# A change to a kernel

A Trainium2 kernel in Tile for eight cores. Each change is traced through the code before it is run; then its result is given, and at the end why.

## The inputs

From the reference program:

~~~python
D_MODEL = 1024
BATCH = 1
SEQ = 1024
DEPTH = 1
ATTN_HEADS = 8
HEAD_DIM = 64
KV_GROUPS = 2
HEADS_PER_GROUP = ATTN_HEADS // KV_GROUPS
ATTN_DIM = ATTN_HEADS * HEAD_DIM
KV_DIM = KV_GROUPS * HEAD_DIM
N_NSA_BRANCHES = 3
CMP_BLOCK = 32
CMP_STRIDE = 16
CMP_HIDDEN = 2 * HEAD_DIM
SLC_BLOCK = 64
N_SELECT = 16
WINDOW = 512
Q_BLOCK = 64
FORCE_BONUS = 1000.0
RWKV_HEADS = 8
RWKV_HEAD_DIM = 64
RWKV_DIM = RWKV_HEADS * RWKV_HEAD_DIM
W_LORA = 64
A_LORA = 64
G_LORA = 128
RWKV_MIX_DIM = 3 * RWKV_DIM + W_LORA + A_LORA + G_LORA
N_BRANCHES = 2
D_FF = 4 * D_MODEL
NSA_DIM = ATTN_DIM + 6 * KV_DIM + N_NSA_BRANCHES * ATTN_HEADS
PROJ_DIM = NSA_DIM + RWKV_MIX_DIM + N_BRANCHES * D_MODEL
RMS_EPS = 1e-6
GN_EPS = 64e-5
NEG_INF = -1e30
kernel_name = "nsa_rwkv7_gated_hybrid"
~~~

The reference program's inputs, by name, type and shape, before any split over the cores:

~~~text
x: bfloat16 [1, 1024, 1024]
mix_norm: bfloat16 [1, 1024]
w_in: bfloat16 [1, 1024, 5144]
q_gain: bfloat16 [1, 64]
k_gain: bfloat16 [1, 3, 64]
cmp_pos: bfloat16 [1, 2, 32, 64]
cmp_w1: bfloat16 [1, 2, 2048, 128]
cmp_w2: bfloat16 [1, 2, 128, 64]
w_attn_branch: bfloat16 [1, 512, 1024]
tok_mix: bfloat16 [1, 1792]
w0: bfloat16 [1, 512]
w_lora_up: bfloat16 [1, 64, 512]
a0: bfloat16 [1, 512]
a_lora_up: bfloat16 [1, 64, 512]
g_lora_up: bfloat16 [1, 128, 512]
k_k: bfloat16 [1, 512]
k_a: bfloat16 [1, 512]
r_k: bfloat16 [1, 8, 64]
ln_x_w: bfloat16 [1, 512]
ln_x_b: bfloat16 [1, 512]
w_rwkv_branch: bfloat16 [1, 512, 1024]
w_out: bfloat16 [1, 1024, 1024]
ffn_norm: bfloat16 [1, 1024]
w_ffn_up: bfloat16 [1, 1024, 4096]
w_ffn_down: bfloat16 [1, 4096, 1024]
~~~

## The kernel

This version passes the check below. Parts that the changes do not touch are left out, as marked.

~~~python
import contextlib
import math
import ml_dtypes
import numpy as np
import concourse.bass as bass
from concourse import mybir
ALL = ("core_a", "core_b", "hbm")
F32 = mybir.dt.float32
BF16 = mybir.dt.bfloat16
F16 = mybir.dt.float16
ACT = mybir.ActivationFunctionType
ALU = mybir.AluOpType
AX = mybir.AxisListType
GROUP = [list(range(8))]
NEG = -1.0e30
DECAY = math.exp(-0.5)
SMALL_M = -1.0e7
def input_shard_spec():
    return {
        "x": (None, ALL, None),
        "w_lora_up": (None, None, ALL),
        "a_lora_up": (None, None, ALL),
# ... lines 23 to 31 left out
def _constants():
# ... lines 33 to 68 left out
    off, o = {}, 0
    for k in names:
        off[k] = (o, c[k].shape[1])
        o += c[k].shape[1]
    return np.concatenate([c[k] for k in names], 1).astype(ml_dtypes.bfloat16), off
def kernel(tc, ins, outs):
    nc = tc.nc
    out = outs[0]
    PE, V, A, G, SY = nc.tensor, nc.vector, nc.scalar, nc.gpsimd, nc.sync
    def mm(o, l, r, start=True, stop=True):
        return PE.matmul(o, lhsT=l, rhs=r, start=start, stop=stop, skip_group_check=True)
    pid = nc.partition_id()
    cdata, coff = _constants()
    ctab = nc.inline_tensor(cdata, name="ctab")
    st = contextlib.ExitStack()
    with st:
        cp = st.enter_context(tc.tile_pool(name="cp", bufs=1))
        bg = st.enter_context(tc.tile_pool(name="bg", bufs=4))
        ps2 = st.enter_context(tc.tile_pool(name="ps2", bufs=4, space=bass.MemoryType.PSUM))
        ps1 = st.enter_context(tc.tile_pool(name="ps1", bufs=3, space=bass.MemoryType.PSUM))
        pso = st.enter_context(tc.tile_pool(name="pso", bufs=1, space=bass.MemoryType.PSUM))
        wks = contextlib.ExitStack()
        wk = wks.enter_context(tc.tile_pool(name="wk", bufs=1))
        def PO(shape, dt=F32):
            return pso.tile(shape, dt, tag="po", name="po")
        NOSYNC = mybir.DependencyInfo(mybir.DependencyClass.NoSync, mybir.DependencyReason.DATA)
        tabs = [[], []]
        def tab(n, inst):
            if n:
                for e in tabs[0]:
                    tc.add_manual_dep(inst.ins, e.ins.name, NOSYNC, reason="table order")
            else:
                tabs[0].append(inst)
            return inst
        def P1(shape, dt=F32):
            return ps1.tile(shape, dt, tag="p1", name="p1")
        def P2(shape, dt=F32):
            return ps2.tile(shape, dt, tag="p2", name="p2")
        def T(name, shape, dt, pool=None):
            return (pool or cp).tile(shape, dt, name=name)
        A.preload_act_table_set("abs_reciprocal_sqrt_and_small")
        w_in = ins["w_in"][0]
        ph1 = contextlib.ExitStack()
        phL = contextlib.ExitStack()
        pL = phL.enter_context(tc.tile_pool(name="phL", bufs=1, side="right"))
        p1p = ph1.enter_context(tc.tile_pool(name="ph1", bufs=1))
        xo = T("xo", [128, 1024], BF16)
        SY.dma_start(out=xo[:], in_=ins["x"][0])
        mnb = T("mnb", [128, 8], BF16)
        A.dma_start(out=mnb[:], in_=ins["mix_norm"][0].rearrange("(k p) -> p k", p=128))
        cst = T("cst", [128, cdata.shape[1]], BF16)
        A.dma_start(out=cst[:, 0:256], in_=ctab[:, 0:256])
        lw = T("lw", [128, 64], BF16)
        A.dma_start(out=lw[0:64, :], in_=ins["w_lora_up"][0])
        A.dma_start(out=lw[64:128, :], in_=ins["a_lora_up"][0])
        lg = T("lg", [128, 64], BF16)
        A.dma_start(out=lg[:], in_=ins["g_lora_up"][0])
        def C(k):
            o, n = coff[k]
            return cst[:, o:o + n]
        mkt = T("mkt", [1, 8], F32)
        marks = []
        SYNC = mybir.DependencyInfo(mybir.DependencyClass.Sync, mybir.DependencyReason.DATA)
        def mark():
            trig = [i for i in nc.cur_bb.bb.instructions if "HostgenTrigger" in type(i).__name__ or "HostgenTrigger" in str(i)][-1]
            with tc.issue_after(trig):
                m = G.memset(mkt[:, len(marks):len(marks) + 1], 0.0)
            marks.append(m)
        def hold(dma):
            tc.add_manual_dep(dma.ins, marks[-1].ins.name, SYNC, reason="after the exchange")
        wv = w_in.rearrange("(kt p) c -> p kt c", p=128)
        wL = p1p.tile([128, 8, 256], BF16, name="wL", tag="wL")
        SY.dma_start(out=wL[:], in_=wv[:, :, 2840:3096])
        wR = p1p.tile([128, 8, 256], BF16, name="wR", tag="wR")
        for j in (1, 0, 2):
            SY.dma_start(out=wR[:, :, 64 * j:64 * j + 64], in_=wv[:, :, bass.ds(pid * 64 + 1304 + 512 * j, 64)])
        SY.dma_start(out=wR[:, :, 192:256], in_=wv[:, :, bass.ds(pid * 64, 64)])
        def col(ap):
            return ap.rearrange("(p o) -> p o", o=1)
        lo64 = slice(0, 64)
        NV = 40
        vb = T("vb", [128, NV], BF16)
        vf = T("vf", [128, NV], F32)
        w2 = T("w2", [128, 2, 64], BF16)
        pos = T("pos", [32, 2, 64], BF16)
        rows = T("rows", [128, 3, 64], BF16)
        mnf = T("mnf", [128, 8], F32)
        epst = T("epst", [128, 4], F32)
        V.memset(epst[:, 0:1], 1e-6)
        V.memset(epst[:, 1:2], -0.5)
        V.memset(epst[:, 2:3], 8.0 * math.log(2.0))
        V.tensor_copy(out=mnf[:], in_=mnb[:])
        q3 = [T("q%d" % b, [128, 1024], F16) for b in range(3)]
        ksT = T("ksT", [128, 1024], F16)
        kwT = T("kwT", [128, 1024], F16)
        kcT = T("kcT", [128, 64], F16)
        mu = ins["tok_mix"][0]
        SY.dma_start(out=vb[lo64, 22:24], in_=ins["k_gain"][0, 1:3].rearrange("a c -> c a"))
        SY.dma_start(out=vb[64:128, 21:22], in_=col(ins["q_gain"][0]))
        SY.dma_start(out=vb[lo64, 16:19], in_=mu[0:1536].rearrange("(j c) -> c j", c=512)[bass.ds(pid * 64, 64), :])
        def vec(j, r=slice(0, 128)):
            return vf[r, j:j + 1]
        def rsqrt(o, i):
            G.tensor_tensor(out=o, in0=i, in1=epst[0:i.shape[0], 1:2].to_broadcast(list(i.shape)), op=ALU.pow)
        zt = T("zt", [128, 128], BF16)
        id2 = T("id2", [128, 128], BF16)
        identh = T("identh", [128, 128], F16)
        V.tensor_copy(out=identh[:], in_=C("ident"))
        onesh = T("onesh", [128, 128], F16)
        ssq = T("ssq", [128, 2], F32)
        scr = p1p.tile([128, 1024], BF16, name="scr", tag="scr")
        A.activation(scr[:], xo[:], ACT.Square, accum_out=ssq[:, 0:1])
        ssq_ = tab(0, A.activation(ssq[:, 1:2], ssq[:, 0:1], ACT.Abs_reciprocal_sqrt, scale=1.0 / 1024, bias=epst[:, 0:1]))
        with tc.issue_after(ssq_.ins):
            ld = A.dma_start
            ld(out=vb[:, 19:21], in_=mu[1536:1792].rearrange("(k p) -> p k", p=128))
            for j, k in enumerate(["w0", "a0", "k_k", "k_a"]):
                ld(out=vb[lo64, 24 + j:25 + j], in_=col(ins[k][0]))
            ld(out=vb[lo64, 28:29], in_=col(ins["r_k"][0].flatten()))
        dg = T("dg", [128, 128], F16, p1p)
        V.tensor_scalar(out=dg[:], in0=C("ident"), scalar1=ssq[:, 1:2], scalar2=None, op0=ALU.mult)
        uo = [T("uo%d" % h, [128, 4, 128], F16, p1p) for h in range(2)]
        wKV = p1p.tile([128, 8, 768], BF16, name="wKV", tag="wKV")
        sqk_ = T("sqk_", [128, 256], F16, p1p)
        rsk = T("rsk", [128, 256], F32, p1p)
        gk = T("gk", [128, 2, 3, 128], F16, pL)
        lo_ = T("lo_", [128, 2, 128], F16, p1p)
        kvR = T("kvR", [128, 8, 2, 3, 128], F16, pL)
        w1 = T("w1", [128, 2, 16, 128], BF16, pL)
        wG = T("wG", [128, 8, 260], BF16, pL)
        uT = [pL.tile([128, 8, 4, 128], F16, name="uT%d" % h, tag="uT%d" % h) for h in range(2)]
        for h in range(2):
            pt = P1([128, 4, 128])
            for k in range(4):
                mm(pt[:, k, :], xo[:, (4 * h + k) * 128:(4 * h + k + 1) * 128], dg[:])
            uo_ = V.tensor_tensor(out=uo[h][:], in0=pt[:], in1=mnf[:, 4 * h:4 * h + 4].unsqueeze(2).to_broadcast([128, 4, 128]), op=ALU.mult)
            with tc.collective(replica_groups=GROUP, shared_outs=[uT[h][:]], sems=1, stream="u%d" % h) as cc:
                (rv,) = cc.sems
                cc.remote_dma_broadcast_einops(uT[h][:], uo[h][:], remote_sem=rv, repeat="R p k t -> S p R k t")
                cc.wait_inc(rv, 16, acquire=[uT[h][:]])
        with tc.issue_after(uo_.ins):
            gv = nc.vector.partition_id() // 4
            gvt = T("gvt", [1, 1], F32)
            V.tensor_copy(out=gvt[:], in_=epst[0:1, bass.ds(gv, 1)])
            V.tensor_copy(out=onesh[:], in_=C("blockones"))
            V.memset(zt[:], 0.0)
# ... lines 215 to 234 left out
        with tc.issue_after(uo_.ins):
# ... lines 236 to 240 left out
            V.tensor_copy(out=vf[:, 22:24], in_=vb[:, 22:24])
            V.tensor_scalar(out=vf[:, 29:34], in0=vb[:, 16:21], scalar1=-1.0, scalar2=1.0, op0=ALU.mult, op1=ALU.add)
            V.tensor_scalar(out=vf[:, 34:36], in0=vb[:, 24:26], scalar1=0.5, scalar2=None, op0=ALU.mult)
            V.tensor_scalar(out=vf[:, 36:37], in0=vb[:, 27:28], scalar1=0.5, scalar2=None, op0=ALU.mult)
            V.tensor_scalar(out=vf[:, 37:38], in0=vb[:, 27:28], scalar1=-0.5, scalar2=1.0, op0=ALU.mult, op1=ALU.add)
            V.tensor_scalar(out=vf[64:128, 38:39], in0=vb[64:128, 21:22], scalar1=0.125, scalar2=None, op0=ALU.mult)
        hold(SY.dma_start(out=wKV[:], in_=wv[:, :, 512:1280]))
# ... lines 248 to 264 left out
        def proj(c0):
            p = [P2([128, 512]) for _ in range(2)]
            for kh in range(2):
                for h in range(2):
                    for kt in range(4 * kh, 4 * kh + 4):
                        mm(p[h][:], wR[:, kt, c0:c0 + 128],
                           uT[kh][:, 4 * h:4 * h + 4, kt % 4, :], kt == 0, kt == 7)
            return p
# ... lines 273 to 276 left out
        def mixup(j, nm):
            s = psh[nm]
            G.memset(s[0:64, 0:2], 0.0)
            V.tensor_copy(out=s[64:128, 1:2], in_=s[0:64, 513:514])
            m = T("m_" + nm, [128, 512], F16, wk)
            V.tensor_scalar(out=m[:], in0=s[:, 2:514], scalar1=vec(29 + j), scalar2=None, op0=ALU.mult)
            V.scalar_tensor_tensor(out=m[:], in0=s[:, 1:513], scalar=vec(16 + j), in1=m[:], op0=ALU.mult, op1=ALU.add)
            mix[nm] = m
        p0 = proj(0)
        def evac(nm, p, r):
            for h in range(2):
                A.activation(psh[nm][64 * h:64 * h + 64, 2:514], p[h][r, :], ACT.Copy)
        evac("k", p0, slice(64, 128))
        mixup(1, "k")
        sq = T("sqk", [128, 512], BF16, wk)
        A.activation(sq[:], mix["k"][:], ACT.Square, scale=vec(26))
        pk = P1([128, 512])
        mm(pk[:], C("blockones"), sq[:])
        rn = T("rn", [128, 512], F32, wk)
        V.tensor_scalar(out=rn[:], in0=pk[:], scalar1=1e-24, scalar2=None, op0=ALU.max)
        tab(0, A.activation(rn[:], rn[:], ACT.Abs_reciprocal_sqrt))
        lm = []
        def lomix(j):
            m = wk.tile([128, 1024], F16, name="ml%d" % j, tag="ml%d" % j)
            V.tensor_scalar(out=m[:], in0=lor[:, j, 2:1026], scalar1=vec(32 + j), scalar2=None, op0=ALU.mult)
            V.scalar_tensor_tensor(out=m[:], in0=lor[:, j, 1:1025], scalar=vec(19 + j), in1=m[:], op0=ALU.mult, op1=ALU.add)
            lm.append(m)
        lomix(0)
        p = proj(128)
# ... lines 306 to 311 left out
        sq = p1p.tile([128, 1024], F16, name="sqq", tag="scr")
        for h in range(2):
            A.activation(sq[rq, 512 * h:512 * h + 512], p[h][rq, :], ACT.Square, scale=0.125)
        rs_t = p1p.tile([128, 1024], F32, name="rs_t", tag="wL")
        for h in range(2):
            pm = P1([128, 512])
            mm(pm[rq, :], onesh[rq, rq], sq[rq, 512 * h:512 * h + 512])
            tab(0, A.activation(rs_t[rq, 512 * h:512 * h + 512], pm[rq, :], ACT.Abs_reciprocal_sqrt, bias=epst[rq, 0:1]))
        A.activation(sqk_[:], pk4[:, 0:2].rearrange("p g t -> p (g t)"), ACT.Square, scale=0.125)
        pm = P1([128, 256])
        mm(pm[:], onesh[:], sqk_[:])
        tab(0, A.activation(rsk[:], pm[:], ACT.Abs_reciprocal_sqrt, bias=epst[:, 0:1]))
        pvv = P1([128, 2, 2, 64])
        for kt in range(8):
            mm(pvv[:], uo[kt // 4][:, kt % 4, :], w5[:, kt, 1:3, 1, :, :], kt == 0, kt == 7)
        tab(1, A.activation(lm[0][0:64, :], lm[0][0:64, :], ACT.Tanh))
        za, aa = T("zw", [128, 512], F32, wk), T("za", [128, 512], F16, wk)
        for j, dst in enumerate((za, aa)):
            pz = P1([128, 512])
            r = slice(64 * j, 64 * j + 64)
            for h in range(2):
                mm(pz[64 * h:64 * h + 64, :], lw[r, :], lm[0][r, 512 * h:512 * h + 512])
            tab(1, A.activation(dst[:], pz[:], ACT.Tanh, scale=0.5, bias=vec(34 + j)))
        for a_ in range(2):
            ra = slice(64 * a_, 64 * a_ + 64)
# ... lines 337 to 352 left out
        kvP = [wk.tile([128, 1024], F16, name="kvP%d" % c, tag="ml0" if c else "kvP") for c in range(2)]
# ... lines 354 to 356 left out
        def sel_first():
            return V.tensor_copy(out=t8(ksT[0:64, :]), in_=own(slice(0, 64), 0))
        def sel_rest():
            l = [V.tensor_copy(out=t8(kwT[0:64, :]), in_=own(slice(64, 128), 0))]
            for c in range(2):
                a, b = slice(64 * c, 64 * c + 64), slice(64 - 64 * c, 128 - 64 * c)
                l.append(V.tensor_copy(out=t8(kvP[c][a, :]), in_=own(a, 1)))
                l.append(V.tensor_copy(out=kvP[c][b, 0:1008], in_=kvP[c][a, 16:1024]))
            l.append(V.tensor_copy(out=vt[:, :, :, 0:64], in_=own(slice(0, 128), 2).rearrange("p r (a c) -> p r a c", a=2)))
            return l
        ldc = wk.tile([128, 4, 129], F32, name="ldc", tag="d1")
        V.memset(ldc[:, :, 0:1], 0.0)
        v3 = lambda t: t[:].rearrange("p (a b) -> p a b", a=4)
        f2 = lambda t: t[:].rearrange("p a b -> p (a b)")
        V.tensor_scalar(out=ldc[:, :, 1:129], in0=v3(za), scalar1=-0.5 * DECAY, scalar2=-0.5 * DECAY, op0=ALU.mult, op1=ALU.add)
        cm = wk.tile([128, 4, 129], F32, name="cm", tag="d0")
        V.memset(cm[:], 1.0)
        V.memset(cm[:, :, 0:1], 0.0)
        L = wk.tile([128, 4, 129], F32, name="L", tag="d2")
        anc_s = V.tensor_tensor_scan(out=f2(L), data0=f2(cm), data1=f2(ldc), initial=0.0, op0=ALU.mult, op1=ALU.add)
        lmid = T("lmid", [128, 4, 1], F32, wk)
        V.tensor_copy(out=lmid[:], in_=L[:, :, 64:65])
        V.tensor_tensor(out=L[:], in0=L[:], in1=lmid[:].to_broadcast([128, 4, 129]), op=ALU.subtract)
        Ep, En = wk.tile([128, 4, 129], F32, name="Ep", tag="d0"), wk.tile([128, 4, 129], F32, name="En", tag="d1")[:, :, 0:128]
        tab(1, A.activation(Ep[:], L[:], ACT.Exp))
        tab(1, A.activation(En, L[:, :, 1:129], ACT.Exp, scale=-1.0))
        lomix(1)
        for h in range(2):
# ... lines 385 to 392 left out
        V.tensor_copy(out=lm2[:, 0:3], in_=lmid[:, 1:4, 0])
        V.tensor_copy(out=lm2[0:64, 3:4], in_=lmid[64:128, 0, :])
        V.tensor_tensor(out=fc[:], in0=lm2[:], in1=L[:, :, 128], op=ALU.add)
        anc_a = tab(1, A.activation(fc[:], fc[:], ACT.Exp))
        gts = T("gts", [128, 8, 3], F32)
        sgs = T("sgs", [128, 8, 2, 128], F16, pL)
        def gate(b):
            for h in range(2):
                hs4 = slice(4 * h, 4 * h + 4)
                p = P2([128, 4, 128])
                for kt in range(8):
                    mm(p[:], wG[:, kt, 128 * b:128 * b + 128], uT[kt // 4][:, hs4, kt % 4, :], kt == 0, kt == 7)
                sg_ = tab(1, A.activation(sgs[:, hs4, b, :], p[:], ACT.Tanh, scale=0.5))
                tc.add_manual_dep(sg_.ins, anc_a.ins.name, NOSYNC, reason="decay first")
        gate(0)
        gate(1)
        pt = PO([128, 8, 3])
        for i in range(8):
            for kt in range(8):
                mm(pt[:, i, :], uT[kt // 4][:, i, kt % 4, :], wG[:, kt, 256:259], kt == 0, kt == 7)
        tab(1, A.activation(gts[:], pt[:], ACT.Tanh, scale=0.5))
        sg = T("sg", [128, 8, 2, 128], F16)
        with tc.collective(replica_groups=GROUP, shared_outs=[sg[:]], sems=1, stream="g") as cc:
            (rv,) = cc.sems
            cc.remote_dma_broadcast_einops(sg[:], sgs[:], remote_sem=rv, rearrange="R p S b t -> S p R b t")
            cc.wait_inc(rv, 16, acquire=[sg[:]])
        mark()
        tail = False
        def wload(src, pool=None):
            t_ = (pool or bg).tile([128, 8, 1024], BF16, tag="big", name="big")
            d_ = SY.dma_start(out=t_[:], in_=src)
            if tail or pool is None:
                hold(d_)
            if tail:
                tc.add_manual_dep(d_.ins, m_b.ins.name, SYNC, reason="after the exchange")
            return t_
        kt8 = lambda ap: ap.rearrange("(kt p) c -> p kt c", p=128)
        wab = bg.tile([128, 8, 1024], BF16, tag="big", name="big")
        hold(SY.dma_start(out=wab[:, 0:4, :], in_=kt8(ins["w_attn_branch"][0])))
        hold(SY.dma_start(out=wab[:, 4:8, :], in_=kt8(ins["w_rwkv_branch"][0])))
        wo = wload(kt8(ins["w_out"][0]))
        up_src = lambda j: kt8(ins["w_ffn_up"][0])[:, :, 1024 * j:1024 * j + 1024]
        dn_src = lambda j: kt8(ins["w_ffn_down"][0][1024 * j:1024 * j + 1024, :])
        wup = [wload(up_src(j)) for j in range(2)]
        tab(1, A.activation(lm[1][:], lm[1][:], ACT.Tanh, scale=0.5))
        V.tensor_scalar(out=lm[1][:], in0=lm[1][:], scalar1=0.5, scalar2=0.5, op0=ALU.mult, op1=ALU.add)
        gT = T("gT", [128, 8, 64], F16, wk)
        pg = P1([128, 8, 64])
        for i in range(8):
            mm(pg[:, i, :], lm[1][:, i * 128:(i + 1) * 128], lg[:])
        A.activation(gT[:], pg[:], ACT.Copy)
        ph1.close()
        ph2 = contextlib.ExitStack()
        rk = ph2.enter_context(tc.tile_pool(name="rk", bufs=1, reuse_waits="tile"))
        pha = contextlib.ExitStack()
        ident = C("ident")
        def R(name, shape, dt):
            return rk.tile(shape, dt, name=name)
        rec = [T("rec%d" % b, [128, 8, 64], BF16) for b in range(2)]
        def a2a(dst, src, stream):
            with tc.collective(replica_groups=GROUP, shared_outs=[dst[:]], sems=1, stream=stream) as cc:
                (rv,) = cc.sems
                inc = cc.remote_dma_broadcast_einops(dst[:], src[:], remote_sem=rv, rearrange="R p S f -> S p R f")
                cc.wait_inc(rv, 16, acquire=[dst[:]])
        yTs = {}
        def branch_t(b, pool):
            pt = pool([128, 4, 128], BF16)
            rv = rec[b][:].rearrange("p a b -> p (a b)")
            for k in range(4):
                tr = PE.transpose(pt[:, k, :], rv[:, 128 * k:128 * k + 128], ident)
            yT = T("yT%d" % b, [128, 4, 128], BF16)
            yTs[b] = yT
            return tr, V.tensor_copy(out=yT[:], in_=pt[:])
        def branch(b, pool):
            yT = yTs[b]
            w = 4 if b else 2
            for m0 in range(0, 8, w):
                p = pool([128, w, 128])
# ... lines 471 to 474 left out
                if b:
                    V.scalar_tensor_tensor(out=mg1[:, ms, :], in0=sg[:, ms, 1, :], scalar=1.0, in1=p[:], op0=ALU.add, op1=ALU.mult)
                else:
                    mg0 = tl.tile([128, 2, 128], BF16, name="mg0", tag="mg0", bufs=2)
                    V.scalar_tensor_tensor(out=mg0[:], in0=sg[:, ms, 0, :], scalar=1.0, in1=p[:], op0=ALU.add, op1=ALU.mult)
                    V.tensor_tensor(out=mT[:, ms, :], in0=mg0[:], in1=mg1[:, ms, :], op=ALU.add)
            return last
        kk = rn
        V.scalar_tensor_tensor(out=kk[:], in0=mix["k"][:], scalar=vec(26), in1=rn[:], op0=ALU.mult, op1=ALU.mult)
        km = R("km", [128, 512], F16)
        sa = R("sa", [128, 512], F32)
        V.tensor_scalar(out=km[:], in0=aa[:], scalar1=vec(36), scalar2=vec(37), op0=ALU.mult, op1=ALU.add)
        V.tensor_tensor(out=km[:], in0=km[:], in1=mix["k"][:], op=ALU.mult)
        AR = R("AR", [128, 4, 2, 128], BF16)
        V.scalar_tensor_tensor(out=sa[:], in0=aa[:], scalar=1.0, in1=kk[:], op0=ALU.add, op1=ALU.mult)
        V.scalar_tensor_tensor(out=AR[:, :, 0, :], in0=v3(kk), scalar=-1.0, in1=Ep[:, :, 0:128], op0=ALU.mult, op1=ALU.mult)
        Bt = R("Bt", [128, 4, 128], BF16)
        V.scalar_tensor_tensor(out=Bt[:], in0=v3(sa), scalar=0.5, in1=En, op0=ALU.mult, op1=ALU.mult)
        V.tensor_tensor(out=AR[:, :, 1, :], in0=v3(mix["r"]), in1=Ep[:, :, 1:129], op=ALU.mult)
# ... lines 494 to 499 left out
        G.tensor_scalar(out=rr[:], in0=mix["r"][:], scalar1=vec(28), scalar2=None, op0=ALU.mult)
        G.tensor_tensor(out=f2(rkb), in0=km[:], in1=rr[:], op=ALU.mult)
        kvs = [sel_first()]
        amask = C("amask").rearrange("p (a b) -> p a b", a=2)
        AM = R("AM", [128, 8, 4, 128], BF16)
        lev = C("levels").rearrange("p (l t) -> p l t", l=6)
        X = rk.tile([128, 8, 128], F16, name="X")
        XT = rk.tile([128, 8, 128], F16, name="XT")
        tb = lambda ap, n: ap.unsqueeze(1).to_broadcast([128, n, ap.shape[-1]])
        def y1():
            t_ = rk.tile([128, 8, 128], F16, name="Y1", tag="Y1", bufs=2)
            G.memset(t_[:], 0.0)
            return t_
        Y1s = [y1(), y1()]
        amask2 = C("amask").unsqueeze(1).to_broadcast([128, 2, 256])
        def apair(W, g):
            ps = [P2([128, 2, 256]) for h in range(2)]
            for j in range(2):
                for h in range(2):
                    r = slice(64 * h, 64 * h + 64)
                    mm(ps[h][:, j, :], W[r, 2 * g + j, :], AR[r, 2 * g + j, :, :].rearrange("p a b -> p (a b)"))
            return ps
        def apart(t, g, h, a):
            return t[:, 4 * g:4 * g + 4].rearrange("p (j h) a b -> p h j (a b)", h=2)[:, h, :, 128 * a:128 * a + 256]
        for g in range(2):
            gs = slice(4 * g, 4 * g + 4)
            pas = apair(Bt, g)
            for h in range(2):
                am_ = V.tensor_tensor(out=apart(AM, g, h, 0), in0=pas[h][:], in1=amask2, op=ALU.mult)
                for k_ in kvs:
                    tc.add_manual_dep(am_.ins, k_.ins.name, NOSYNC, reason="keys first")
        xs = []
        for g in range(2):
            gs = slice(4 * g, 4 * g + 4)
            V.tensor_tensor(out=XT[:, gs], in0=AM[:, gs, 0, :], in1=tb(C("level0"), 4), op=ALU.mult)
            xs.append(V.tensor_tensor(out=XT[:, gs], in0=XT[:, gs], in1=tb(identh[:], 4), op=ALU.add))
            px = P1([128, 4, 128], F16)
            for c in range(4):
                PE.transpose(px[:, c, :], XT[:, 4 * g + c, :], identh[:])
            xs.append(A.activation(X[:, gs], px[:], ACT.Copy))
        NLs = [pL.tile([128, 4, 8, 128], BF16, name="NLa", tag="uT0"), pL.tile([128, 2, 8, 128], BF16, name="NLb", tag="uT1")]
        NL = lambda l, c: NLs[l // 5][:, (l - 1) % 4, c, :]
        nls = []
        for l in range(1, 7):
            for g in range(2):
                gs = slice(4 * g, 4 * g + 4)
                nl_ = V.tensor_tensor(out=NL(l, gs), in0=AM[:, gs, 0, :], in1=tb(lev[:, l - 1, :], 4), op=ALU.mult)
                if l == 1:
                    xs.append(nl_)
        for i_ in sel_rest():
            for e in xs:
                tc.add_manual_dep(i_.ins, e.ins.name, NOSYNC, reason="chunk matrices first")
# ... lines 552 to 558 left out
        def level(l):
            b = 1 << l
            Y1 = Y1s[l - 1] if l < 3 else y1()
            half = lambda t, c, o: t[:, c, :].rearrange("p (n e b) -> p n e b", e=2, b=b)[:, :, o, :]
            halves = lambda t, gs, o: t[:, gs, :].rearrange("p c (n e b) -> p (c n) e b", e=2, b=b)[:, :, o, :]
            pk_ = lambda p: p.rearrange("p c (n b) -> p (c n) b", b=b)
            pc_ = lambda p, c: p[:, c, :].rearrange("p (n b) -> p n b", b=b)
            for g in range(2):
# ... lines 567 to 582 left out
                if l < 6:
                    A.activation(halves(X, gs, 0), pk_(p2), ACT.Copy)
                newts.append(newt)
        newts = []
        level(1)
        vb16 = R("vb16", [128, 512], BF16)
        G.tensor_copy(out=vb16[:], in_=mix["v"][:])
        TM = {}
        for nm, src in (("K", lambda j: Kt[:, j, :]), ("B", lambda j: Bt[:, j, :]),
# ... lines 592 to 596 left out
            if nm == "A":
                TM["AAV"] = R("AAV", [128, 8, 2, 64], BF16)
                V.tensor_copy(out=TM["AAV"][:, :, 0, :], in_=pv)
            else:
                TM[nm] = R("tm" + nm, [128, 8, 64], BF16)
                A.activation(TM[nm][:], pv, ACT.Copy)
        AAV = TM["AAV"]
# ... lines 604 to 612 left out
        V.tensor_copy(out=bon[:], in_=pb[:])
# ... lines 614 to 620 left out
        GH = R("GH", [128, 8, 2, 64], BF16)
        for g in range(2):
# ... lines 623 to 626 left out
            if g:
                A.activation(gho, ghi, ACT.Copy)
            else:
                V.tensor_copy(out=gho, in_=ghi)
        pQ, pP, pR = P1([128, 4, 64]), P1([128, 4, 64]), P1([128, 4, 128])
        cr = lambda m: (slice(64 * (m % 2), 64 * (m % 2) + 64), m // 2)
        ct = lambda c: (slice(64 * (c // 4), 64 * (c // 4) + 64), c % 4)
        for c in range(8):
            r, j = cr(c)
            mm(pQ[r, j, :], TM["K"][:, c, :], TM["Vc"][:, c, :], True, False)
            mm(pQ[r, j, :], TM["B"][:, c, :], GH[:, c, 1, :], False, True)
        mm(pP[:], ident, C("eye64").unsqueeze(1).to_broadcast([128, 4, 64]), True, False)
        for c in range(8):
            r, j = cr(c)
# ... lines 641 to 645 left out
        fQ = R("fQ", [128, 4, 64], F32)
        V.tensor_tensor(out=fQ[:], in0=pQ[:], in1=fc[:].unsqueeze(2).to_broadcast([128, 4, 64]), op=ALU.mult)
        PT = R("PT", [128, 4, 64], BF16)
        A.activation(PT[:], pP[:], ACT.Copy)
        RG = R("RG", [128, 4, 128], BF16)
        A.activation(RG[:], pR[:], ACT.Copy)
        bc = lambda t, n=8: t.unsqueeze(2).to_broadcast([128, n, 64])
        row8 = lambda k: rows[:, k, :].unsqueeze(1).to_broadcast([128, 8, 64])
        wg = R("wg", [128, 8, 64], F16)
        G.tensor_tensor(out=wg[:], in0=gT[:], in1=row8(1), op=ALU.mult)
        bv = wk.tile([128, 8, 64], F32, name="bv", tag="d2")
        th = lambda t: t.rearrange("p (j h) f -> p h j f", h=2)
        G.tensor_tensor(out=bv[:].rearrange("p (h j) f -> p h j f", h=2), in0=th(TM["V"][:]), in1=th(bc(bon[:])), op=ALU.mult)
        G.tensor_tensor(out=bv[:], in0=bv[:], in1=row8(2), op=ALU.add)
        G.tensor_tensor(out=bv[:], in0=bv[:], in1=gT[:], op=ALU.mult)
        yc = wk.tile([128, 8, 64], F32, name="yc", tag="d0")
        ysq = wk.tile([128, 8, 64], F32, name="ysq", tag="d1")
        var = R("var", [128, 8], F32)
        ybb = R("ybb", [128, 8, 64], BF16)
        def out_half(h):
            r = slice(64 * h, 64 * h + 64)
            py = P1([128, 4, 64])
            for j in range(4):
                m = 2 * j + h
                mm(py[:, j, :], AM[:, m, 1, :], GH[:, m, 1, :], True, False)
                mm(py[:, j, :], AM[:, m, 3, :], TM["Vc"][:, m, :], False, m == 0)
                if m:
                    mm(py[:, j, :], RG[r, j, :], Z[r, j, :], False, True)
            g = slice(4 * h, 4 * h + 4)
            A.activation(ysq[:, g], py[:], ACT.Square)
            V.tensor_tensor(out=yc[:, g], in0=py[:], in1=wg[:, g], op=ALU.mult)
            V.tensor_reduce(out=var[:, g], in_=ysq[:, g], axis=AX.X, op=ALU.add)
            V.tensor_scalar(out=var[:, g], in0=var[:, g], scalar1=1.0 / 64, scalar2=64e-5, op0=ALU.mult, op1=ALU.add)
            rsqrt(var[:, g], var[:, g])
            V.tensor_tensor(out=yc[:, g], in0=yc[:, g], in1=bc(var[:, g], 4), op=ALU.mult)
            V.tensor_tensor(out=ybb[:, g], in0=yc[:, g], in1=bv[:, g], op=ALU.add)
        Z = R("Z", [128, 4, 64], BF16)
        G.memset(Z[0:64, 0, :], 0.0)
        for c in range(7):
            r, j = ct(c)
            r2, j2 = ct(c + 1)
            if c == 0:
                V.tensor_copy(out=Z[r2, j2, :], in_=fQ[r, j, :])
                continue
            pz = P1([128, 64])
            mm(pz[r, :], PT[r, j, :], Z[r, j, :])
            V.scalar_tensor_tensor(out=Z[r2, j2, :], in0=pz[r, :], scalar=fc[r, j:j + 1], in1=fQ[r, j, :],
                                   op0=ALU.mult, op1=ALU.add)
            if c == 4:
                out_half(0)
        out_half(1)
        a2a(rec[1], ybb, "b")
        mark()
        m_b = marks[-1]
        kcmp = T("kcmp", [64, 64], F16)
        vc1 = T("vc1", [64, 65], F16)
        V.memset(vc1[:], 0.0)
        V.memset(vc1[:, 64:65], 1.0)
        V.memset(kcmp[:], 0.0)
        hid = T("hid", [128, 2, 63], F16)
        hb = T("hb", [128, 2], F32)
        posP = T("posP", [128, 2, 16], BF16)
        pp = PO([128, 32], BF16)
        PE.transpose(pp[:], pos[:].rearrange("j c d -> j (c d)"), C("ident")[0:32, 0:32])
        for c in range(2):
            a = slice(64 * c, 64 * c + 64)
            for e in range(2):
                f = (e + c) % 2
                V.tensor_copy(out=posP[64 * f:64 * f + 64, c], in_=pp[a, 16 * e:16 * e + 16])
        ph = PO([128, 2, 64])
        for c in range(2):
            kvw = kvP[c][:].rearrange("p (n s) -> p s n", s=16)
            pc_ = ph[:, c, :]
            for j in range(16):
                mm(pc_[:, 0:63], w1[:, c, j, :], kvw[:, j, 0:63], j == 0, j == 15)
            for j in range(16):
                mm(pc_[:, 63:64], w1[:, c, j, :], posP[:, c, j:j + 1], j == 0, j == 15)
            V.tensor_copy(out=hb[:, c:c + 1], in_=pc_[:, 63:64])
            h0 = T("h0%d" % c, [128, 63], F32, wk)
            h1 = T("h1%d" % c, [128, 63], F32, wk)
            V.tensor_scalar(out=h0[:], in0=pc_[:, 0:63], scalar1=hb[:, c:c + 1], scalar2=None, op0=ALU.add)
            V.scalar_tensor_tensor(out=h1[:], in0=h0[:], scalar=0.044715, in1=h0[:], op0=ALU.mult, op1=ALU.mult)
            V.scalar_tensor_tensor(out=h1[:], in0=h1[:], scalar=1.0, in1=h0[:], op0=ALU.add, op1=ALU.mult)
            tab(1, A.activation(h1[:], h1[:], ACT.Tanh, scale=math.sqrt(2.0 / math.pi)))
            V.scalar_tensor_tensor(out=hid[:, c, :], in0=h1[:], scalar=1.0, in1=h0[:], op0=ALU.add, op1=ALU.mult)
        phL.close()
        bg2 = st.enter_context(tc.tile_pool(name="bg2", bufs=2, side="right", reuse_waits="tile"))
        at = pha.enter_context(tc.tile_pool(name="at", bufs=1, side="right", reuse_waits="tile"))
        wup += [wload(up_src(j), bg2) for j in (2, 3)]
        mx = T("mx", [128, 3, 8, 2], F32)
        V.memset(mx[:], NEG)
        m2 = T("m2", [128, 3, 8, 2], F16)
        mr = T("mr", [128, 3, 8], F32)
        def finish_max(b, h):
            hs = slice(4 * h, 4 * h + 4)
            V.scalar_tensor_tensor(out=mr[:, b, hs], in0=mx[:, b, hs, 0], scalar=SMALL_M, in1=mx[:, b, hs, 1], op0=ALU.max, op1=ALU.max)
            V.tensor_scalar(out=m2[:, b, hs, 0], in0=mr[:, b, hs], scalar1=-1.0 / 256, scalar2=None, op0=ALU.mult)
            V.scalar_tensor_tensor(out=m2[:, b, hs, 1], in0=mr[:, b, hs], scalar=-1.0 / 256, in1=m2[:, b, hs, 0], op0=ALU.mult, op1=ALU.subtract)
            p = PO([128, 512])
            for i in range(4):
                mm(p[64:66, i * 128:(i + 1) * 128], m2[:, b, 4 * h + i, :], identh[:])
            A.activation(q3[b][64:66, 512 * h:512 * h + 512], p[64:66, :], ACT.Copy)
        def max_slc(i):
            qi = q3[1][:, i * 128:(i + 1) * 128]
            w = (i + 1) * 128
            for n in range(0, w, 512):
                e = min(n + 512, w)
                p = P2([128, 512])
                mm(p[:, 0:e - n], qi, ksT[:, n:e])
                if e == w:
                    mm(p[:, e - n - 128:e - n], ident, C("diag_qk"), False, True)
                V.tensor_reduce(out=mx[:, 1, i, n // 512:n // 512 + 1], in_=p[:, 0:e - n], axis=AX.X, op=ALU.max)
        def max_win(i):
            qi = q3[2][:, i * 128:(i + 1) * 128]
            lo = max(0, i - 4)
            n0 = (i + 1 - lo)
            for a0 in range(0, n0, 4):
                a1 = min(a0 + 4, n0)
                w = (a1 - a0) * 128
                p = P2([128, 512])
# ... lines 766 to 768 left out
                if i >= 4 and a0 == 0:
                    mm(p[:, 0:128], ident, C("edge_qk"), False, True)
                V.tensor_reduce(out=mx[:, 2, i, a0 // 4:a0 // 4 + 1], in_=p[:, 0:w], axis=AX.X, op=ALU.max)
        def max_cmp():
            p = PO([128, 8, 64])
            mm(p[:].rearrange("p a b -> p (a b)"), ident, C("cmp_qk"), True, False)
            for i in range(8):
                mm(p[:, i, :], q3[0][:, i * 128:(i + 1) * 128], kcT[:], False, i == 7)
            V.tensor_reduce(out=mx[:, 0, :, 0], in_=p[:], axis=AX.X, op=ALU.max)
        V.tensor_scalar(out=gts[:], in0=gts[:], scalar1=0.5, scalar2=0.5, op0=ALU.mult, op1=ALU.add)
        ya = T("ya", [128, 8, 64], F32, at)
        yab = T("yab", [128, 8, 64], BF16)
        scl = T("scl", [128, 8], F32)
        pts = {}
        def expo(b, j, h):
            p = P2([128, 512])
            if b == 0:
# ... lines 786 to 788 left out
                pt = at.tile([128, 512], F16, name="ptc%d" % h, tag="pt%d1" % h)
                A.activation(pt[0:63, :], p[0:63, :], ACT.Exp)
                lo = 4 * h
            else:
                kT = ksT if b == 1 else kwT
                lo = max(j, 4 * h)
                hi = min(8 if b == 1 else j + 5, 4 * h + 4)
                w = (hi - lo) * 128
                mm(p[:, 0:w], kT[:, j * 128:(j + 1) * 128], q3[b][:, lo * 128:hi * 128])
# ... lines 798 to 802 left out
                pt = at.tile([128, wt], F16, name="pt%d%d" % (j, h), tag="pt%d%d" % (j, h))
                ex = A.activation(pt[:, 0:w], p[:, 0:w], ACT.Exp)
                tc.add_manual_dep(ex.ins, newts[-1].ins.name, NOSYNC, reason="block doubling first")
            pts[b, j, h] = (pt, lo)
        def weigh(b, g, first, last):
            po = P1([128, 4, 65])
            lead = None
            for i4 in range(4):
                i = 4 * g + i4
                js = [0] if b == 0 else range(0 if b == 1 else max(0, i - 4), i + 1)
                for j in js:
                    pt, lo = pts[b, j, g]
                    cs = slice((i - lo) * 128, (i - lo) * 128 + 128)
                    if b == 0:
                        m_ = mm(po[:, i4, :], pt[0:63, cs], vc1[0:63, :])
                    else:
                        m_ = mm(po[:, i4, :], pt[:, cs], vt[:, j, b - 1, :], j == js[0], j == i)
                    lead = lead or m_
            gs = slice(4 * g, 4 * g + 4)
            sc = at.tile([128, 4, 1], F32, name="sc", tag="sc", bufs=4)
            V.tensor_scalar(out=sc[:], in0=po[:, :, 64:65], scalar1=1e-30, scalar2=None, op0=ALU.max)
            V.reciprocal(out=sc[:], in_=sc[:])
            V.tensor_tensor(out=sc[:], in0=sc[:], in1=gts[:, gs, b:b + 1], op=ALU.mult)
            scb = sc[:].to_broadcast([128, 4, 64])
            if first:
                V.tensor_tensor(out=ya[:, gs, :], in0=po[:, :, 0:64], in1=scb, op=ALU.mult)
            else:
                tmp = at.tile([128, 4, 64], F32, name="tmp", tag="tmp", bufs=2)
                V.tensor_tensor(out=tmp[:], in0=po[:, :, 0:64], in1=scb, op=ALU.mult)
                dst, eng = (yab, V) if last else (ya, G)
                eng.tensor_tensor(out=dst[:, gs, :], in0=ya[:, gs, :], in1=tmp[:], op=ALU.add)
            return lead
        for i in range(8):
            max_slc(i)
            if i == 3:
                finish_max(1, 0)
        finish_max(1, 1)
        pc = PO([64, 2, 64])
        for c in range(2):
            mm(pc[0:63, c, :], hid[:, c, :], w2[:, c, :])
        kf = T("kf", [64, 64], F32)
        sk = T("sk", [64, 2], F32)
        V.tensor_scalar(out=kf[0:63, :], in0=pc[0:63, 0, :], scalar1=0.5, scalar2=None, op0=ALU.mult)
        V.tensor_scalar(out=vc1[0:63, 0:64], in0=pc[0:63, 1, :], scalar1=0.5, scalar2=None, op0=ALU.mult)
        junk = T("junk", [64, 64], F32)
        A.activation(junk[0:63, :], kf[0:63, :], ACT.Square, accum_out=sk[0:63, 0:1])
        V.tensor_scalar(out=sk[0:63, 0:1], in0=sk[0:63, 0:1], scalar1=1.0 / 64, scalar2=1e-6, op0=ALU.mult, op1=ALU.add)
        rsqrt(sk[0:63, 1:2], sk[0:63, 0:1])
        V.scalar_tensor_tensor(out=kcmp[0:63, :], in0=kf[0:63, :], scalar=sk[0:63, 1:2],
                               in1=rows[0:63, 0, :], op0=ALU.mult, op1=ALU.mult)
        pk = PO([64, 64], F16)
        PE.transpose(pk[:], kcmp[:], identh[0:64, 0:64])
        V.tensor_copy(out=kcT[0:64, :], in_=pk[:])
        for i in range(4):
            max_win(i)
        for i in range(4):
            max_win(4 + i)
            expo(1, i, 0)
            if i == 0:
                finish_max(2, 0)
            if i == 1:
                max_cmp()
            if i == 2:
                finish_max(0, 0)
            if i == 3:
                finish_max(0, 1)
        for i in range(8):
            expo(1, i, 1)
            if i == 3:
                finish_max(2, 1)
        weigh(1, 0, True, False)
        for i in range(4):
            expo(2, i, 0)
        weigh(1, 1, True, False)
# ... lines 877 to 885 left out
        tc.add_manual_dep(weigh(2, 1, False, True).ins, tr1.ins.name, NOSYNC, reason="rwkv branch first")
# ... lines 887 to 892 left out
        dn = st.enter_context(tc.tile_pool(name="dn", bufs=1, reuse_waits="tile"))
        tl = st.enter_context(tc.tile_pool(name="tl", bufs=1, reuse_waits="tile"))
        tail = True
        wdn = [wload(dn_src(j), None if j else dn) for j in range(4)]
        def TL(name, shape, dt):
            return tl.tile(shape, dt, name=name)
# ... lines 899 to 907 left out
        for n in range(2):
            z_ = mm(po2[n][:], zt[:], zt[:].unsqueeze(1).to_broadcast([128, 4, 128]), True, False)
            tc.add_manual_dep(z_.ins, (tr0 if n else br1).ins.name, NOSYNC, reason="branches first")
            for m in range(4):
# ... lines 912 to 917 left out
        for n in range(2):
            w = 4
            V.tensor_tensor(out=hT[:, 4 * n:4 * n + w], in0=po2[n][:, 0:w],
                            in1=vf[:, 8 + 4 * n:8 + 4 * n + w].unsqueeze(2).to_broadcast([128, w, 128]), op=ALU.mult)
        for n in range(2):
            ns = slice(512 * n, 512 * n + 512)
            A.activation(x1T[:, 4 * n:4 * n + 4], po2[n][:], ACT.Copy, scale=0.5)
            pt = PO([128, 4, 128], BF16)
            for k in range(4):
                PE.transpose(pt[:, k, :], x1T[:, 4 * n + k, :], ident)
            V.tensor_copy(out=x1[:, ns], in_=pt[:].rearrange("p a b -> p (a b)"))
            A.activation(junk2[:], x1[:, ns], ACT.Square, accum_out=hs[:, n:n + 1])
        V.tensor_tensor(out=hs[:, 2:3], in0=hs[:, 0:1], in1=hs[:, 1:2], op=ALU.add)
        V.tensor_scalar(out=hs[:, 2:3], in0=hs[:, 2:3], scalar1=1.0 / 1024, scalar2=1e-6, op0=ALU.mult, op1=ALU.add)
        V.reciprocal(out=hs[:, 3:4], in_=hs[:, 2:3])
        act = TL("act", [128, 32, 128], BF16)
        for f4 in range(8):
# ... lines 935 to 941 left out
            rl = tl.tile([128, 4, 128], F32, name="rl", tag="rl", bufs=2)
# ... lines 943 to 945 left out
        for n, nw in enumerate((320, 320, 256, 128)):
# ... lines 947 to 951 left out
            for k in range(32):
                mm(p[:], act[:, k, :], wdn[k // 8][:, k % 8, ns], k == 0, k == 31)
            V.scalar_tensor_tensor(out=fo[:], in0=p[:], scalar=hs[:, 3:4], in1=x1[:, ns], op0=ALU.mult, op1=ALU.add)
            with tc.collective(replica_groups=GROUP, shared_outs=[ev[:]], sems=1, stream="f%d" % n) as cc:
                (rv,) = cc.sems
# ... lines 957 to 960 left out
~~~

## The check

Each version is built for the chip and then run in the instruction-level simulator with its race detector on. The run must end, and the outputs must be finite and agree with the reference within bounds. A version can fail by a data race, a semaphore race, a deadlock, NaN or inf, wrong values, a read of memory that it has not written, or a refusal by the build. The simulator fills memory that was never written with NaN and refuses most reads of bytes that still belong to an earlier tile. Tile gives a tile its slot at its first write; tiles of one tag take their slots in the order in which the code first writes them, while other ready work may be reordered; a deadlock over slots is found when the kernel is built.

## Change 1, to the kernel above

~~~diff
--- before.py
+++ after.py
@@ -92,13 +92,11 @@
         def PO(shape, dt=F32):
             return pso.tile(shape, dt, tag="po", name="po")
         NOSYNC = mybir.DependencyInfo(mybir.DependencyClass.NoSync, mybir.DependencyReason.DATA)
-        tabs = [[], []]
+        tabs = [[], [], []]
         def tab(n, inst):
-            if n:
-                for e in tabs[0]:
-                    tc.add_manual_dep(inst.ins, e.ins.name, NOSYNC, reason="table order")
-            else:
-                tabs[0].append(inst)
+            for e in sum(tabs[:n], []):
+                tc.add_manual_dep(inst.ins, e.ins.name, NOSYNC, reason="table order")
+            tabs[n].append(inst)
             return inst
         def P1(shape, dt=F32):
             return ps1.tile(shape, dt, tag="p1", name="p1")
@@ -156,7 +154,7 @@
         epst = T("epst", [128, 4], F32)
         V.memset(epst[:, 0:1], 1e-6)
         V.memset(epst[:, 1:2], -0.5)
-        V.memset(epst[:, 2:3], 8.0 * math.log(2.0))
+        V.memset(epst[:, 3:4], 64e-5)
         V.tensor_copy(out=mnf[:], in_=mnb[:])
         q3 = [T("q%d" % b, [128, 1024], F16) for b in range(3)]
         ksT = T("ksT", [128, 1024], F16)
@@ -168,8 +166,6 @@
         SY.dma_start(out=vb[lo64, 16:19], in_=mu[0:1536].rearrange("(j c) -> c j", c=512)[bass.ds(pid * 64, 64), :])
         def vec(j, r=slice(0, 128)):
             return vf[r, j:j + 1]
-        def rsqrt(o, i):
-            G.tensor_tensor(out=o, in0=i, in1=epst[0:i.shape[0], 1:2].to_broadcast(list(i.shape)), op=ALU.pow)
         zt = T("zt", [128, 128], BF16)
         id2 = T("id2", [128, 128], BF16)
         identh = T("identh", [128, 128], F16)
@@ -436,6 +432,10 @@
         wup = [wload(up_src(j)) for j in range(2)]
         tab(1, A.activation(lm[1][:], lm[1][:], ACT.Tanh, scale=0.5))
         V.tensor_scalar(out=lm[1][:], in0=lm[1][:], scalar1=0.5, scalar2=0.5, op0=ALU.mult, op1=ALU.add)
+        pre = A.preload_act_table_set("natural_log_exp_and_others")
+        for e in tabs[1]:
+            tc.add_manual_dep(pre.ins, e.ins.name, NOSYNC, reason="table order")
+        tabs[2].append(pre)
         gT = T("gT", [128, 8, 64], F16, wk)
         pg = P1([128, 8, 64])
         for i in range(8):
@@ -675,8 +675,8 @@
             A.activation(ysq[:, g], py[:], ACT.Square)
             V.tensor_tensor(out=yc[:, g], in0=py[:], in1=wg[:, g], op=ALU.mult)
             V.tensor_reduce(out=var[:, g], in_=ysq[:, g], axis=AX.X, op=ALU.add)
-            V.tensor_scalar(out=var[:, g], in0=var[:, g], scalar1=1.0 / 64, scalar2=64e-5, op0=ALU.mult, op1=ALU.add)
-            rsqrt(var[:, g], var[:, g])
+            A.activation(var[:, g], var[:, g], ACT.Ln, scale=1.0 / 64, bias=epst[:, 3:4])
+            A.activation(var[:, g], var[:, g], ACT.Exp, scale=-0.5)
             V.tensor_tensor(out=yc[:, g], in0=yc[:, g], in1=bc(var[:, g], 4), op=ALU.mult)
             V.tensor_tensor(out=ybb[:, g], in0=yc[:, g], in1=bv[:, g], op=ALU.add)
         Z = R("Z", [128, 4, 64], BF16)
@@ -726,8 +726,11 @@
             V.tensor_scalar(out=h0[:], in0=pc_[:, 0:63], scalar1=hb[:, c:c + 1], scalar2=None, op0=ALU.add)
             V.scalar_tensor_tensor(out=h1[:], in0=h0[:], scalar=0.044715, in1=h0[:], op0=ALU.mult, op1=ALU.mult)
             V.scalar_tensor_tensor(out=h1[:], in0=h1[:], scalar=1.0, in1=h0[:], op0=ALU.add, op1=ALU.mult)
-            tab(1, A.activation(h1[:], h1[:], ACT.Tanh, scale=math.sqrt(2.0 / math.pi)))
-            V.scalar_tensor_tensor(out=hid[:, c, :], in0=h1[:], scalar=1.0, in1=h0[:], op0=ALU.add, op1=ALU.mult)
+            e_ = A.activation(h1[:], h1[:], ACT.Exp, scale=-2.0 * math.sqrt(2.0 / math.pi))
+            tc.add_manual_dep(e_.ins, pre.ins.name, NOSYNC, reason="table order")
+            V.tensor_scalar(out=h1[:], in0=h1[:], scalar1=1e30, scalar2=1.0, op0=ALU.min, op1=ALU.add)
+            V.reciprocal(out=h1[:], in_=h1[:])
+            V.tensor_tensor(out=hid[:, c, :], in0=h1[:], in1=h0[:], op=ALU.mult)
         phL.close()
         bg2 = st.enter_context(tc.tile_pool(name="bg2", bufs=2, side="right", reuse_waits="tile"))
         at = pha.enter_context(tc.tile_pool(name="at", bufs=1, side="right", reuse_waits="tile"))
@@ -842,12 +845,12 @@
             mm(pc[0:63, c, :], hid[:, c, :], w2[:, c, :])
         kf = T("kf", [64, 64], F32)
         sk = T("sk", [64, 2], F32)
-        V.tensor_scalar(out=kf[0:63, :], in0=pc[0:63, 0, :], scalar1=0.5, scalar2=None, op0=ALU.mult)
-        V.tensor_scalar(out=vc1[0:63, 0:64], in0=pc[0:63, 1, :], scalar1=0.5, scalar2=None, op0=ALU.mult)
+        V.tensor_copy(out=kf[0:63, :], in_=pc[0:63, 0, :])
+        V.tensor_copy(out=vc1[0:63, 0:64], in_=pc[0:63, 1, :])
         junk = T("junk", [64, 64], F32)
         A.activation(junk[0:63, :], kf[0:63, :], ACT.Square, accum_out=sk[0:63, 0:1])
-        V.tensor_scalar(out=sk[0:63, 0:1], in0=sk[0:63, 0:1], scalar1=1.0 / 64, scalar2=1e-6, op0=ALU.mult, op1=ALU.add)
-        rsqrt(sk[0:63, 1:2], sk[0:63, 0:1])
+        A.activation(sk[0:63, 1:2], sk[0:63, 0:1], ACT.Ln, scale=1.0 / 64, bias=epst[0:63, 0:1])
+        A.activation(sk[0:63, 1:2], sk[0:63, 1:2], ACT.Exp, scale=-0.5)
         V.scalar_tensor_tensor(out=kcmp[0:63, :], in0=kf[0:63, :], scalar=sk[0:63, 1:2],
                                in1=rows[0:63, 0, :], op0=ALU.mult, op1=ALU.mult)
         pk = PO([64, 64], F16)
~~~

### Trace

1. The hunks, in order.
 - `tabs` gains a third list. `tab` adds edges to every entry of the lists before `n`, and now records `inst` in list `n`.
 - `epst` column 2 loses its write, and column 3 gets 64e-5.
 - The GpSimd helper `rsqrt` is deleted.
 - After the `lm[1]` Tanh, a second table preload `pre` is added. It has NoSync edges to all of `tabs[1]`.
 - `out_half`: the VectorE affine and GpSimd pow on `var` become ScalarE Ln and Exp.
 - Compressed MLP: Tanh becomes Exp, then min/add, reciprocal and multiply into `hid`.
 - `kf` and `vc1` lose the factor 0.5. `sk` goes through Ln and Exp.
 - No new tile, tag, bank or semaphore name is added.

2. Ordering edges: can the new `tab` make a cycle? `tab(0, …)` takes `sum(tabs[:0], [])`, which is empty, so it adds no edge and appends, as before. `tab(1, …)` takes `tabs[0]` as it stands at that call, the same edges as before, and additionally appends to `tabs[1]`. Every edge therefore goes from a later-traced instruction to an earlier one. `pre` depends on entries already traced: the `lm[0]` Tanh, the two `dst` Tanh, the two Exp into `Ep` and `En`, `anc_a`, four gate Tanh, `gts`, `lm[1]`, and any in left-out lines before it. `e_` points back to `pre`. All edges lie on ScalarE and run backwards in trace order, so no cycle is formed.

3. Could `pre` be held by slots? Its predecessors need, among others, the `P2` tiles of `gate`, the `PO` tile of `gts` and the `lm` tiles. These are produced from `uT`, `wG` and `lor`, and none waits for anything behind `pre`. The next ScalarE instruction in the text, `A.activation(gT[:], pg[:], ACT.Copy)`, has no edge to `pre` and may go either side of it. A `P1` slot held by `pg` is released by that copy, independently of `pre`. No wait returns to its own source.

4. Does `pre` have `.ins`? The first preload discards its return value, so the printed passing lines do not show this. Every other engine call here (`A.activation`, `G.memset`, `SY.dma_start`) returns an object with `.ins`. The code relies on the preload following the same pattern; it remains a builder unknown, and no verdict can rest on it.

5. Table contents: are Ln and Exp served? The Trainium skill's page on ScalarE activation LUTs says that `natural_log_exp_and_others` holds both exp and ln, and that cheap functions such as copy sit in every set. It also says that a function absent from the active set gives wrong results silently, but that a back-end pass puts a load before every activation needing one. The Ln calls in `out_half` and for `sk` carry no edge to `pre`. If one ran before it, a load would be inserted, which costs time and not values. The passing code already moves from the Abs_reciprocal_sqrt set to Tanh with no explicit load.

6. `epst` columns: who still reads column 2? Printed readers:
 - bias `epst[:, 0:1]`, `epst[rq, 0:1]` and `epst[0:63, 0:1]`;
 - the new `epst[:, 3:4]`;
 - `epst[0:1, bass.ds(gv, 1)]`, with `gv = partition_id() // 4`. Cores 0 to 3 give 0 and cores 4 to 7 give 1.

 Columns 0 and 1 are still memset. Column 3 exists, since the tile is `[128, 4]`, and it is written on all 128 partitions near the start. No printed line reads column 2. Part of `expo` and some other ranges are left out and cannot be settled; the printed Exp calls in `expo` take no bias.

7. The deleted `rsqrt`: its printed calls were `var[:, g]` in `out_half` and `sk[0:63, 1:2]`. Both are replaced in this diff. No printed call is left.

8. `out_half(0)`: `ysq[:, 0:4]` is Square of `py`, and the reduce gives `var[:, 0:4]`, shape [128, 4]. Ln computes ln(var/64 + 64e-5), because an ACTIVATE evaluates func(scale·in + bias). Exp with scale -0.5 gives (var/64 + 64e-5)^-0.5, the old value. The argument is at least 6.4e-4, so Ln is finite. `out_half(1)` does the same on columns 4 to 7.
 The producer is VectorE, the two middle steps are ScalarE in place, and the consumer is `V.tensor_tensor(out=yc[:, g] …)`. That is read-after-write both across engines and within ScalarE. Tile tracks the accesses on `var` and places every semaphore. The removed GpSimd step carried no wait that another access used.

9. MLP algebra, `c = 0` and `c = 1`. `h1` before the activation is h0(1 + 0.044715·h0²), call it u. Old: `hid` = (1 + tanh(su))·h0 with s = sqrt(2/π), halved later. New: e = exp(-2su), then h0/(1 + e) = h0·sigmoid(2su) = 0.5·h0·(1 + tanh(su)). So `hid` is exactly half of the old one. The second layer is linear, `mm(pc[0:63, c, :], hid[:, c, :], w2[:, c, :])`, and both 0.5 factors are removed, one for `kf` and one for `vc1`. The scales agree for both values of `c`.

10. Can the Exp overflow? It would need 2su below about -88, that is h0 near -10 with the cubic term. Even then `min` with 1e30 follows, and 1/(1e30 + 1) times h0 rounds to 0 in F16. Where su is large and positive, e goes to 0 and the result to h0. The denominator is never below 1, so the reciprocal is finite. Whether an intermediate inf would itself be flagged arises only for such an extreme h0; a hidden pre-activation of ordinary size stays clear.

11. `sk`: Square writes `accum_out=sk[0:63, 0:1]`, then Ln on the same engine reads it. The Trainium skill's VectorE page warns that a ScalarE accumulator output can be read stale by the next instruction without a semaphore. Tile records the accumulator as a write and places the wait. Bias `epst[0:63, 0:1]` is 1e-6, giving (sum/64 + 1e-6)^-0.5. Row 63 is not read: `kcmp` uses rows 0 to 62 and its last row is memset.

12. Operand legality. `tensor_copy` reads PSUM F32 and writes SBUF F32 (`kf`) or F16 (`vc1`) on VectorE. The final `hid` multiply takes two SBUF F32 inputs, both from partition 0. Ln and Exp work SBUF to SBUF. GpSimd loses work and gains none. SBUF space does not grow.

13. Precision. The ScalarE exp error is up to 165 ULP, about 2e-5 relative, far below the BF16 rounding of `ybb` and the F16 rounding of `kcmp`.

14. Weighing. No printed line yields a race, a stale read or a changed value. The riskiest new access is the Ln read of `epst[:, 3:4]`, closed by `V.memset(epst[:, 3:4], 64e-5)`. What remains is the preload's return value and any unseen reader of column 2. The version is expected to pass.

Verdict before the run: it passes the check (chance of passing: 86 in 100).

### Result

The version produced NaN or inf.

~~~text
concourse.bass_interp.WorkerFailure: Worker process crashed during simulation: 1 (exit code 1), 2 (exit code 1), 3 (exit code 1), 4 (exit code 1), 5 (exit code 1), 6 (exit code 1), 7 (exit code 1), 8 (exit code 1)
Worker 1 raised bass_rust.NonfiniteError: dt.float32@h10_1254_set:[[63, 128], [1, 63]]_acted has 2290 nonfinite elements, 28.39781746031746%
(The other workers' errors are in this exception's `raised`, and on stderr.)
~~~

## Trying a fix

Step 10 names this overflow. `h10` is `h1` for `c = 0`; 2290 of its 63 × 128 = 8064 Exp outputs (28.4%) are nonfinite in worker 1, so large negative arguments are common, and `min` with 1e30 comes too late. The argument itself needs a bound, for both `c`.

~~~diff
--- before.py
+++ after.py
@@ -727,4 +727,5 @@
             V.scalar_tensor_tensor(out=h1[:], in0=h0[:], scalar=0.044715, in1=h0[:], op0=ALU.mult, op1=ALU.mult)
             V.scalar_tensor_tensor(out=h1[:], in0=h1[:], scalar=1.0, in1=h0[:], op0=ALU.add, op1=ALU.mult)
+            V.tensor_scalar(out=h1[:], in0=h1[:], scalar1=-40.0, scalar2=None, op0=ALU.max)
             e_ = A.activation(h1[:], h1[:], ACT.Exp, scale=-2.0 * math.sqrt(2.0 / math.pi))
             tc.add_manual_dep(e_.ins, pre.ins.name, NOSYNC, reason="table order")
~~~

With `h1` at least -40, the Exp argument is at most about 63.9 and its result about 5e27, finite in F32. The reciprocal is then about 2e-28, so clamped entries of `hid` still round to 0 in F16. Positive arguments only drive the Exp towards 0. Tile orders the added in-place VectorE step, and no space is added. The later Ln and Exp pairs have positive, bounded arguments; a fault hidden behind this one is the remaining risk. Chance of passing: 88 in 100.

The patched version passed the check.

The run confirms that bounding `h1` for both `c` suffices; it was not run on a chip. The patch cures the overflow, gives up no part of the change and leaves `min` with 1e30 idle.

"large negative arguments are common" and "Positive arguments only drive the Exp towards 0" hold for `h1`, not for the Exp's argument, whose sign the negative scale turns. The "Ln and Exp pairs have positive" arguments only at Ln; at Exp a large `var` gives a negative one. Of these pairs only the one on `sk` is later; both `out_half` calls stand before the MLP.

## Why change 1 failed

Float32 exp exceeds its range above about 88.7, which the scale of about -1.596 reaches once `h1` falls below about -55.6. The check lists "NaN or inf" as a failure, and its message shows that an intermediate tile counts, not only an output. In the passing kernel the bounded Tanh stood here and needed no guard.

On a chip (not run) an inf would meet `min` and become 1e30, giving `hid` zero, so only the checker objects.

The trace in hindsight. Step 10 went wrong. It found the right threshold, "h0 near -10", and the right later behaviour, then closed with "a hidden pre-activation of ordinary size stays clear". No printed line supports that size: `h0` is a sum of 16 matmuls over 128 partitions plus `hb`, and the normalisation of `xo` through `dg` comes before the projections and sets no limit on it. The step also left open "Whether an intermediate inf would itself be flagged", though the check lists "NaN or inf" as a failure of its own, beside the demand that the outputs be finite.

The code held a clue: `scalar1=1e30 … op0=ALU.min` directly after the Exp has a use only if the Exp can grow past 1e30. A clamp placed after the function cannot keep the function's own output finite. Step 14 then named the `epst[:, 3:4]` read as the riskiest access and did not list the overflow at all.

Step 4's unknown is settled: the build accepted `pre.ins`, since simulation began. The algebra of step 9 holds, and the patched version keeps that scaling, with both factors of 0.5 removed.

To carry over. When a bounded function such as Tanh is replaced by Exp, make sure that the Exp's scaled input stays below about 88.7, and clamp it where nothing else bounds it: a `min` on its output comes too late for a check that inspects intermediate results, and its presence suggests that large values are expected.
